# A change to a kernel

A Trainium2 kernel in Tile. Each change is traced through the code before it is run; then its result is given, and at the end why.

## The inputs

From the reference program:

~~~python
D_MODEL = 2048
BATCH = 1
SEQ = 256
DEPTH = 2
W_CONV = D_MODEL // 2
HEAD_DIM = 64
N_Q_HEADS = (D_MODEL // 2) // HEAD_DIM
N_KV_HEADS = N_Q_HEADS // 4
GQA_GROUP = N_Q_HEADS // N_KV_HEADS
W_ATT = N_Q_HEADS * HEAD_DIM
W_KV = N_KV_HEADS * HEAD_DIM
W_MIX = W_CONV + W_ATT
IN_SPLITS = [W_CONV, W_CONV, W_CONV, W_ATT, W_KV, W_KV, W_ATT]
W_IN = sum(IN_SPLITS)
CONV_WIDTH = 31
CONV_PAD = CONV_WIDTH // 2
WINDOW = 128
BLK = 128
NUM_BUCKETS = 32
MAX_DISTANCE = 128
PLE_DIM = 256
EPS = 1e-6
NEG = -1e30
DEPTH_2 = 1
D_MIX = D_MODEL
RWKV_HEAD = 64
RWKV_WIDTH = D_MIX // 2
RWKV_HEADS = RWKV_WIDTH // RWKV_HEAD
DECAY_LORA = 64
AAA_LORA = 64
GATE_LORA = 160
GN_EPS = 64e-5
QK_NOPE = 128
QK_ROPE = 64
V_HEAD = 128
MLA_WIDTH = D_MIX - RWKV_WIDTH
MLA_HEADS = MLA_WIDTH // V_HEAD
Q_LORA = 512
KV_LORA = 512
ROPE_THETA = 10000.0
Q_BLOCK = 128
D_FF = 5632
CONV_W = 3
NORM_EPS = 1e-6
NEG_INF = -1e30
D_IN = sum(IN_SPLITS_2)
_drawn_inputs = setup_inputs
def setup_inputs(seed=0):
    out = dict(first_inputs(seed))
    for name, value in second_inputs(seed + 1).items():
        if name != "x":
            out[name + "_2"] = value
    return out
def setup_inputs(seed=0):
    import zlib
    import numpy as np
    out = dict(_drawn_inputs(seed))
    spreads = {}
    factors = {'norm_g': 4.811,
     'conv_b': 3.686,
     'cln_g': 6.134,
     'cln_b': 7.198,
     'sink': 8.0,
     'pe_g': 3.612,
     'rwkv_w2_2': 32.399,
     'rwkv_k_k_2': 15.575,
     'rwkv_gn_w_2': 11.149,
     'rwkv_gn_b_2': 31.183,
     'mla_q_norm_g_2': 8.0,
     'mla_kv_norm_g_2': 5.586,
     'ffn_conv_b_2': 19.193,
     'rwkv_k_a_2': 3.38,
     'ffn_norm_g_2': 5.172}
    for name, (base, spread) in spreads.items():
        noise = np.random.default_rng([zlib.crc32(name.encode()), seed]).standard_normal(out[name].shape)
        drawn = base * np.exp(spread * noise) if base else spread * noise
        out[name] = jnp.asarray(drawn.astype(out[name].dtype))
    for name, factor in factors.items():
        out[name] = (out[name] * factor).astype(out[name].dtype)
    return out
~~~

## The kernel

This version passes the check below. Parts that the changes do not touch are left out, as marked.

~~~python
from contextlib import ExitStack
import numpy as np
import concourse.bass as bass
import concourse.tile as tile
from concourse import mybir
F32 = mybir.dt.float32
F32R = mybir.dt.float32r
I32 = mybir.dt.int32
AF = mybir.ActivationFunctionType
ALU = mybir.AluOpType
PSUM = bass.MemoryType.PSUM
DRAM = bass.MemoryType.DRAM
D = 2048
KD = D // 128
SEQ = 256
EPS = 1e-6
NEG = -1e30
NREL = 511
def _const_block():
    p = np.arange(128)
    f = np.arange(128)
    t = np.arange(64)
# ... lines 23 to 50 left out
_CB = _const_block()
# ... lines 52 to 55 left out
def _const_array():
    return np.ascontiguousarray(np.concatenate([v.astype(np.float32) for v in _CB.values()], axis=1))
# ... lines 58 to 72 left out
def bc(ap, n):
    p, x = ap.shape
    return ap.unsqueeze(1).to_broadcast([p, n, x])
class Kern:
    HP, RP = 1200, 6000
    def __init__(self, ctx, tc, A, out, dbg=None):
        self.ctx, self.tc, self.nc, self.A, self.out, self.dbg = ctx, tc, tc.nc, A, out, dbg
        pool = lambda name, bufs, **kw: ctx.enter_context(tc.tile_pool(name=name, bufs=bufs, **kw))
        self.cp = pool("cp", 1)
        self.xs = pool("xs", 8)
        self.wr = pool("wr", 4)
        self.wp = pool("wp", 3)
        self.pl = pool("pl", 3, space=PSUM)
        self.dr = pool("dr", 1, space=DRAM)
        self.uid = 0
        self.vcols = {}
    def nm(self, s):
        self.uid += 1
        return f"{s}_{self.uid}"
    def psum(self, kind, shape, name):
        if self.ph == "b" and kind == "tr":
            kind = "m"
        n = {"o": 1, "p": 1, "m": 1}.get(kind, 2)
        return self.ps.tile(shape, F32, tag=kind, bufs=n, name=self.nm(name))
    def behind(self, ins, other):
        self.tc.add_manual_dep(ins.ins, other.ins.name,
                               mybir.DependencyInfo(mybir.DependencyClass.NoSync, mybir.DependencyReason.DATA), reason="order")
    def dump(self, name, ap):
        if self.dbg and name in self.dbg:
            self.nc.sync.dma_start(self.dbg[name], ap)
    def dump_h(self, name):
        if self.dbg and name in self.dbg:
            for u in range(2):
                self.nc.sync.dma_start(self.dbg[name][:, 8 * u : 8 * u + 8, :], self.hT[u][:])
    def load_consts(self):
        nc, A = self.nc, self.A
        c = self.cp.tile([128, 256], F32, name="cblk")
        self.ident, self.ones = c[:, 0:128], c[:, 128:256]
        self.c = {"ident": self.ident, "ones": self.ones}
        with self.tc.high_priority(offset=20000):
            nc.sync.dma_start(self.ident, A["c_blk"][:, 0:128])
        nc.gpsimd.memset(self.ones, 1.0)
    def vec_cols(self, key, rows, pool=None, eng=None):
# ... lines 116 to 118 left out
        st = self.wk.tile([128, 128], F32, tag="vst", bufs=2, name=self.nm("vst"))
# ... lines 120 to 129 left out
        cols = (pool or self.cp).tile([128, n], F32, name=f"vc_{key}")
# ... lines 131 to 137 left out
    def rsqrt(self, in_ap, scale, eps, tag, pool=None, op1=ALU.add):
# ... lines 139 to 141 left out
        t = lambda s: self.w1.tile([p, n], F32, tag=f"rs{s}_{n}" + ("g" if tag == "rkg" else ""), name=self.nm("rs"))
        x, t1 = t("x"), t("t")
        y = pool.tile([p, n], F32, tag=tag, name=self.nm(tag))
# ... lines 145 to 153 left out
    def rs_cols(self, acc, scale, eps, tag, mul=None, pool=None):
# ... lines 155 to 161 left out
        if mul is not None:
            m = self.wk.tile([128, 2], F32, tag="rcm", name=self.nm("rcm"))
# ... lines 164 to 167 left out
    def bcast(self, rc, tag, pool=None):
        nc = self.nc
        if self.ph == "b":
            rx = self.wk.tile([128, 2, 128], F32, tag="ko", name=self.nm("rbx"))
        else:
            rx = self.w1.tile([128, 2, 128], F32, tag="rbx", name=self.nm("rbx"))
# ... lines 174 to 177 left out
        r = (pool or self.wk).tile([128, SEQ], F32, tag=tag, name=self.nm(tag))
        nc.scalar.copy(r[:], pt[:].rearrange("p b c -> p (b c)"))
        return r
    def slot(self, dt, name):
        return self.xs.tile([128, 8, SEQ], dt, tag="x8", name=self.nm(name))
    def new_split(self, n=2):
        return [self.slot(F32R, "xh") for _ in range(n)], [self.slot(F32R, "xl") for _ in range(n)]
    @staticmethod
    def at(T, k, n=None):
        t = T[k // 8]
        return t[:, k % 8, :] if n is None else t[:, k % 8 : k % 8 + n, :]
    def split_pair(self, S, kt, src):
        nc = self.nc
        h, l = self.at(S[0], kt, 2), self.at(S[1], kt, 2)
        nc.scalar.copy(h, src)
        nc.vector.tensor_tensor(l, src, h.bitcast(F32), ALU.subtract)
    def split_scaled(self, S, kt, src, g):
        nc = self.nc
        h, l = self.at(S[0], kt), self.at(S[1], kt)
        nc.scalar.activation(h, src, AF.Copy, scale=g)
        nc.vector.scalar_tensor_tensor(l, src, g, h.bitcast(F32), ALU.mult, ALU.subtract)
    def wsplit(self, src, shape):
        nc = self.nc
        hi = self.wp.tile(shape, F32R, tag="whi", name=self.nm("whi"))
        lo = self.wp.tile(shape, F32R, tag="wlo", name=self.nm("wlo"))
        nc.scalar.copy(hi[:], src)
        self.lo = nc.vector.tensor_tensor(lo[:], src, hi[:].bitcast(F32), ALU.subtract)
        return hi, lo
    def lin(self, w, row0, kts, c0, S, nt=2, tokens=False, pieces=None):
        nc = self.nc
        xh, xl = S
        ps = self.pl.tile([128, 2, SEQ], F32, tag="lin", name=self.nm("lin"))
        raws = []
        for b in range(0, len(kts), 4):
# ... lines 212 to 215 left out
            r = self.wr.tile([128, 4, 256], F32, tag="wraw", name=self.nm("wraw"))
            o = 0
            for p0, n in pieces or [(c0, nt * 128)]:
                src = w[row0 + ks[0] * 128 : row0 + (ks[-1] + 1) * 128, p0 : p0 + n]
                nc.sync.dma_start(r[:, : len(ks), o : o + n], src.rearrange("(k p) c -> p k c", p=128))
                o += n
            raws.append((r, ks))
            hp.__exit__(None, None, None)
        first, last = (0, kts[0]), (nt - 1, kts[-1])
# ... lines 225 to 240 left out
    def stat_new(self):
        if self.ph == "b":
            return {"n": 0, "acc": self.sqt()}
        return {"n": 0, "acc": self.wk.tile([128, 2, SEQ], F32, tag="acc", bufs=self.accb, name=self.nm("acc"))}
    def sqt(self):
        if self.ph == "b":
            return self.wk.tile([128, 2, SEQ], F32, tag="ko", name=self.nm("sq"))
        return self.w1.tile([128, 2, SEQ], F32, tag="sq", name=self.nm("sq"))
    def stat_add(self, st, src, scale_cols=None):
        nc = self.nc
        first = st["n"] == 0
        st["n"] += 1
        dst = st["acc"] if first else self.sqt()
        if scale_cols is None:
            nc.scalar.activation(dst[:], src, AF.Square)
        else:
            for t in range(2):
                nc.scalar.activation(dst[:, t, :], src[:, t, :], AF.Square, scale=scale_cols[t])
        if not first:
            nc.vector.tensor_tensor(st["acc"][:], st["acc"][:], dst[:], ALU.add)
    def load_x(self):
        nc, A = self.nc, self.A
        self.hT = [self.w1.tile([128, 8, SEQ], F32, name=f"hT{u}") for u in range(2)]
        x = A["x"][0]
        S = self.new_split()
# ... lines 266 to 268 left out
        sums = self.wk.tile([128, 2, 4], F32, tag="xsum", bufs=1, name="xsum")
# ... lines 270 to 274 left out
        for half, xr in enumerate(xrs):
            for pr in range(2):
                kt = half * 4 + pr * 2
                ps = self.psum(("tr", "sc")[pr], [128, 2, SEQ], "xt")
                for t in range(2):
                    for b in range(2):
# ... lines 281 to 287 left out
        for half, xr in enumerate(xrs):
            for b in range(2):
                sq = self.w1.tile([128, 2, SEQ], F32, tag="sq", name=self.nm("sq"))
                ins = nc.scalar.activation(sq[:].rearrange("p a c -> p (a c)"), xr[:, b, :], AF.Square, accum_out=sums[:, b, half : half + 1])
                self.behind(ins, last)
        rc = self.wk.tile([128, 2], F32, tag="rcm", name="rc0")
# ... lines 294 to 296 left out
    def bias_table(self):
        nc, A = self.nc, self.A
        rb = self.w1.tile([33, 16], F32, tag="rb", name="rb")
        oh = self.w1.tile([33, NREL], F32, tag="sq", name="oh")
# ... lines 301 to 303 left out
        ps = self.psum("o", [16, NREL], "bps")
        nc.tensor.matmul(ps[:], lhsT=rb[:], rhs=oh[:], start=True, stop=True)
        F = self.w1.tile([16, NREL], F32, tag="sg", name="bF")
        nc.vector.tensor_copy(F[:], ps[:])
        self.btab = self.dr.tile([16, 128, NREL], F32, name="btab")
        nc.gpsimd.dma_start(self.btab[:], F[:].unsqueeze(1).to_broadcast([16, 128, NREL]))
    def bias_src(self, h):
        flat = self.btab[h].rearrange("a b -> (a b)")
        n = 128 * (NREL - 1)
        return flat[127 : 127 + n].rearrange("(q c) -> q c", c=NREL - 1)[:, :384]
    def silu_pair(self, ps, r2, tag, bufs=2):
        nc = self.nc
        z = self.wk.tile([128, 2, SEQ], F32, tag=tag, bufs=bufs, name=self.nm("z"))
        nc.vector.tensor_tensor(z[:], ps[:], r2, ALU.mult)
        nc.scalar.activation(z[:], z[:], AF.Silu)
        return z
    def gated(self, pv, pg, r2, other):
        nc = self.nc
        sg = self.w1.tile([128, 2, SEQ], F32, tag="sg", name=self.nm("sg"))
        ap = self.wk.tile([128, 2, SEQ + 30], F32, tag="apad", bufs=4, name=self.nm("apad"))
# ... lines 324 to 333 left out
    def layer1(self, i, S, st):
# ... lines 335 to 343 left out
        cy = self.w1.tile([128, 8, SEQ], F32, tag="cy", name=self.nm("cy"))
        apads = []
        ps = []
        for j in range(8):
            ps.append(self.lin(w_in, 0, kall, (j % 2) * 1024 + j // 2 * 256, S))
            first = self.lo0
            if j % 2 == 0 and j > 0:
                apads.append(self.gated(*ps[j - 2 : j], r2, first))
                if (i, j) == (0, 2):
                    self.vectors(0)
        apads.append(self.gated(*ps[6:8], r2, None))
        V = self.v1[i]
        pk = self.lin(w_in, 0, kall, 4096, S)
        kT = self.w1.tile([128, 2, SEQ], F32, tag="sg", name=self.nm("kT"))
# ... lines 358 to 360 left out
        for h in range(2):
# ... lines 362 to 364 left out
            nc.scalar.copy(half(kl, 1 - h)[:, h], half(kl, h)[:, h].bitcast(F32))
        pv = self.lin(w_in, 0, kall, 4352, S, tokens=True)
        vd = self.w1.tile([128, 2, 4, 64], F32, tag="vd", name=self.nm("vd"))
        for b in range(2):
            nc.scalar.activation(vd[:, b].rearrange("p j c -> p (j c)"), pv[:, b, :], AF.Copy, scale=rc[:, b : b + 1])
        Y = self.new_split()
        tail = None
        for j in range(4):
            pq = self.lin(w_in, 0, kall, 3072 + j * 256, S)
            q = self.wk.tile([128, 2, SEQ], F32, tag="q", name=self.nm("q"))
            nc.vector.scalar_tensor_tensor(q[:], pq[:], 0.125, r2, ALU.mult, ALU.mult)
            qs = self.wk.tile([128, 4, SEQ], F32R, tag="qs", name=self.nm("qs"))
            qv = qs[:].rearrange("p (a b) c -> p b a c", b=2)
            for h in range(2):
                nc.scalar.copy(half(qv, h)[:, h], half(q, h))
                nc.vector.tensor_tensor(half(q, h), half(q, h), half(qv, h)[:, h].bitcast(F32), ALU.subtract)
                nc.scalar.copy(half(qv, 1 - h)[:, h], half(q, h))
            pb = self.lin(w_in, 0, kall, 4608 + j * 256, S, tokens=True)
            gz = self.wk.tile([128, 2, SEQ], F32, tag="gz", name=self.nm("gz"))
            for b in range(2):
                nc.scalar.activation(gz[:, b, :], pb[:, b, :], AF.Silu, scale=rc[:, b : b + 1])
            self.attend1(i, j, qs, vd, gz, Y)
            if j == 2:
                E = self.embed_new(i)
# ... lines 389 to 401 left out
        acc = self.wk.tile([128, 2, SEQ], F32, tag="acc", bufs=self.accb, name=self.nm("lnacc"))
        for c in range(0, 8, 2):
# ... lines 404 to 407 left out
            else:
                sq = self.w1.tile([128, 2, SEQ], F32, tag="sq", name=self.nm("sq"))
# ... lines 410 to 412 left out
        for j in range(4):
            pz = self.lin(w_in, 0, kall, 2048 + j * 256, S)
            zz = self.silu_pair(pz, r2, "s", 4)
            y = cy[:, 2 * j : 2 * j + 2, :]
            nc.vector.tensor_tensor(y, y, bc(rl[:], 2), ALU.mult)
# ... lines 418 to 433 left out
        X = self.new_split()
# ... lines 435 to 441 left out
        N = self.new_split()
        st2 = self.stat_new()
        gn = self.ng[i + 1]
        for j in range(8):
            ps = self.lin(A["w_pg"][i], 0, kall, j * 256, X)
            sg = self.w1.tile([128, 2, SEQ], F32, tag="sg", name=self.nm("sg"))
            nc.scalar.activation(sg[:], ps[:], AF.Sigmoid)
            e = self.wk.tile([128, 2, SEQ], F32, tag="q", name=self.nm("e"))
# ... lines 450 to 462 left out
    def attend1(self, i, j, q, vd, gz, Y):
        nc = self.nc
        sk = self.sink[i][:, 4 * j : 4 * j + 4]
        mx = self.wk.tile([128, 4, 2], F32, tag="mx", name=self.nm("mx"))
        den = self.wk.tile([128, 4, 2], F32, tag="den", name=self.nm("den"))
        ex = self.wk.tile([128, 4, 2], F32, tag="ex", name=self.nm("ex"))
        s4 = []
        for g in range(4):
            h = 4 * j + g
            bt = self.wk.tile([128, 384], F32, tag="bt", name=self.nm("bt"))
            nc.gpsimd.dma_start(bt[:], self.bias_src(h))
            ps = self.psum("sc", [128, 2, SEQ], "sc")
            for qb in range(2):
                for u in range(2):
                    nc.tensor.matmul(ps[:, qb, :], lhsT=q[:, g, qb * 128 : qb * 128 + 128], rhs=self.ks[u][:, j, :],
                                     start=(u == 0), stop=(u == 1))
            s = self.wk.tile([128, 2, SEQ], F32, tag="s", bufs=4, name=self.nm("s"))
            for qb in range(2):
                o = 128 * (1 - qb)
                nc.vector.tensor_tensor_reduce(s[:, qb, :], ps[:, qb, :], bt[:, o : o + SEQ], 1.0, sk[:, g : g + 1],
                                               ALU.add, ALU.max, mx[:, g, qb : qb + 1])
            s4.append(s)
        nc.vector.tensor_tensor(ex[:], sk.unsqueeze(2).to_broadcast([128, 4, 2]), mx[:], ALU.subtract)
        nc.vector.tensor_scalar(mx[:], mx[:], -1.0, None, ALU.mult)
# ... lines 487 to 494 left out
        for g in range(4):
# ... lines 496 to 500 left out
            pT = self.wk.tile([128, 2, SEQ], F32, tag="pT", name=self.nm("pT"))
# ... lines 502 to 506 left out
        on = self.wk.tile([128, 2, 4, 64], F32, tag="pT", name=self.nm("on"))
# ... lines 508 to 516 left out
    def embed_new(self, i):
        nc, A = self.nc, self.A
        pr = self.w1.tile([128, 2, 256], F32, tag="pr", name=self.nm("pr"))
        nc.gpsimd.dma_start(pr[:], A["p"][i, 0].rearrange("(b p) c -> p b c", p=128))
        ps = self.psum("tr", [128, 2, SEQ], "ppt")
        for t in range(2):
            for b in range(2):
                nc.tensor.transpose(ps[:, t, b * 128 : b * 128 + 128], pr[:, b, t * 128 : t * 128 + 128], self.ident)
        P = self.w1.tile([128, 4, SEQ], F32R, tag="pp", name=self.nm("pp"))
        nc.scalar.copy(P[:, 0:2, :], ps[:])
        nc.vector.tensor_tensor(P[:, 2:4, :], ps[:], P[:, 0:2, :].bitcast(F32), ALU.subtract)
        return {"P": P, "st": self.stat_new(), "tab": self.dr.tile([128, KD, SEQ], F32, name=f"etab{i}")}
    def embed_part(self, i, q, E):
# ... lines 530 to 532 left out
        for j in (2 * q, 2 * q + 1):
            pe = self.pl.tile([128, 2, SEQ], F32, tag="lin", name=self.nm("lin"))
# ... lines 535 to 537 left out
            ev = self.wk.tile([128, 2, SEQ], F32, tag="q", name=self.nm("ev"))
# ... lines 539 to 542 left out
    def embed_scale(self, E):
        return self.bcast(self.rs_cols(E["st"]["acc"], 1.0 / D, EPS, "rc")[:], "re", pool=self.w1)
    def shift_pair(self, ps, m, out):
        nc = self.nc
        n = ps.shape[1]
        pp = self.wk.tile([128, 2, SEQ + 1], F32, tag="pp", bufs=1, name=self.nm("pp"))
        nc.gpsimd.memset(pp[:, :, 0:1], 0.0)
        cur = pp[:, :n, 1 : SEQ + 1]
        nc.vector.tensor_tensor(cur, ps, bc(self.rr[:], n), ALU.mult)
        for t in range(n):
            nc.scalar.activation(out[t], pp[:, t, 1 : SEQ + 1], AF.Copy, scale=self.omu[:, m + t : m + t + 1])
            nc.vector.scalar_tensor_tensor(out[t], pp[:, t, 0:SEQ], self.mu[:, m + t : m + t + 1], out[t], ALU.mult, ALU.add)
    def t2(self, name, tag="t2"):
        return self.wk.tile([128, 2, SEQ], F32, tag=tag, bufs={"t2": 4, "kk": 2, "OT": 2}[tag], name=self.nm(name))
    def mixers(self, upto):
        nc, A = self.nc, self.A
        w = A["w_in_2"][0]
        kall = list(range(KD))
        X = self.X2
        v2 = lambda ap: ap.rearrange("(k p) -> k p", p=128)
        o1 = CB["dup"][0]
        cb = self.w1.tile([128, o1 - 256], F32, name="cblk2")
        nc.gpsimd.dma_start(cb[:], A["c_blk"][:, 256:o1])
        for k, (o, n) in CB.items():
            if 256 <= o < o1:
                self.c[k] = cb[:, o - 256 : o - 256 + n]
        self.kdr = [self.dr.tile([128, 3, 2, SEQ], F32, name=f"kdr{G}") for G in range(4)]
        self.ydr = self.dr.tile([128, 8, SEQ], F32, name="ydr")
        va = self.vb
        omka = self.cp.tile([128, 8], F32, name="omka")
        nc.vector.tensor_scalar(omka[:], va["ka"], -1.0, 1.0, ALU.mult, ALU.add)
        self.omka = omka
        self.mu = self.vcols["c"][:, 0:27]
        self.omu = self.w1.tile([128, 27], F32, name="omu")
        nc.vector.tensor_scalar(self.omu[:], self.mu, -1.0, 1.0, ALU.mult, ALU.add)
        ps = self.lin(w, 0, kall, 3072, X)
        hw = self.sqt()
        self.hwz = self.w1.tile([128, SEQ], F32, name="hwz")
        self.hg = self.w1.tile([128, 2, SEQ], F32, name="hg")
        self.shift_pair(ps[:], 24, [hw[:, 0, :], hw[:, 1, :]])
        nc.scalar.activation(self.hwz[0:64, :], hw[0:64, 0, :], AF.Tanh)
        nc.scalar.copy(self.hwz[64:128, :], hw[64:128, 0, :])
        nc.scalar.activation(self.hg[:, 0, :], hw[:, 1, :], AF.Sigmoid)
        ps = self.lin(w, 0, kall, None, X, nt=1, pieces=[(3296, 64), (4384, 64)])
        kpe = self.wk.tile([128, SEQ], F32, tag="r", bufs=1, name="kpe")
        self.shift_pair(ps[:, 0:1, :], 26, [kpe[:]])
        nc.gpsimd.memset(self.hg[0:32, 1, :], 0.0)
        nc.scalar.activation(self.hg[32:64, 1, :], kpe[32:64, :], AF.Sigmoid)
        self.bigs = self.make_bigs()
        self.lob, self.lo_ = (self.w1.tile([128, 16, 64], F32, name=n) for n in ("lob", "lo"))
        self.xoc = self.w1.tile([128, 8, 32], F32, name="xoc")
        MT, CQ = 1, 3
        for G in range(4):
            if G == CQ:
                self.mla_inputs(w, X)
            if G == MT:
                self.mla_tables(kpe)
            self.rkv_lin(G, w, X)
            with self.tc.high_priority(offset=self.RP):
                P = self.rwkv_prepare(G)
            if G > 0:
                with self.tc.high_priority(offset=self.RP):
                    self.rwkv_chunks(G - 1, last)
            last = P
        with self.tc.high_priority(offset=self.RP):
            self.rwkv_chunks(3, last)
        if CQ == 4:
            self.mla_inputs(w, X)
        cq, ck = self.cqk
        self.mla_s = self.slot(F32, "mla"), self.slot(F32, "mla")
        Ym = [self.slot(F32R, "yh")], [self.slot(F32R, "yl")]
        for hp in range(4):
            self.mla_pair(hp, cq, ck, Ym)
        wo = A["w_out_2"][0]
        Yr = [self.slot(F32R, "yh")], [self.slot(F32R, "yl")]
        h2 = [self.slot(F32, "h2") for _ in range(2)]
        rf = self.bcast(self.rfc[:], "rq", pool=self.w1)
        for u in range(2):
            nc.gpsimd.dma_start(h2[u][:], self.hdr[:, 8 * u : 8 * u + 8, :])
            for k in range(8):
                nc.vector.scalar_tensor_tensor(h2[u][:, k, :], h2[u][:, k, :], self.fg[:, 8 * u + k : 8 * u + k + 1], rf[:],
                                               ALU.mult, ALU.mult)
        def load_y(G):
            yt = self.sqt()
            nc.gpsimd.dma_start(yt[:], self.ydr[:, 2 * G : 2 * G + 2, :])
            self.split_pair(Yr, 2 * G, yt[:])
        for j in range(8):
            ps = self.lin(wo, 1024, list(range(8)), j * 256, Ym)
            hh = self.at(h2, 2 * j, 2)
            nc.vector.tensor_tensor(hh, hh, ps[:], ALU.add)
        for G in range(3):
# ... lines 634 to 643 left out
        self.x2 = self.dr.tile([128, KD, SEQ], F32, name="x2")
# ... lines 645 to 677 left out
    def head_scale(self, sq, scale, eps, op1, kind, tag):
        nc = self.nc
        ss = self.psum(kind, [128, 2, 2, 2], "ss")
        for b in range(2):
            for t in range(2):
                nc.tensor.matmul(ss[:, b, t, :], lhsT=sq[:, t, b * 128 : b * 128 + 128], rhs=self.c["hsel"],
                                 start=True, stop=True)
        rk = self.rsqrt(ss[:].rearrange("p b t h -> p (b t h)"), scale, eps, "rk" + tag, op1=op1)
        rv = rk[:].rearrange("p (b t h) -> p b t h", b=2, t=2)
# ... lines 687 to 694 left out
    def rkv_lin(self, G, w, X):
        nc, V = self.nc, self.vb
        for u, c0 in enumerate((1024, 0, 2048)):
            ps = self.lin(w, 0, list(range(KD)), c0 + G * 256, X)
            m0 = c0 // 128 + 2 * G
            o = self.wk.tile([128, 2, SEQ], F32, tag="ko", name=self.nm("ko"))
            self.shift_pair(ps[:], m0, [o[:, 0, :], o[:, 1, :]])
            nc.gpsimd.dma_start(self.kdr[G][:, u], o[:])
    def rwkv_prepare(self, G):
        nc, A, V = self.nc, self.A, self.vb
        C = float(np.exp(-0.5))
        col = lambda key, t: V[key][:, 2 * G + t : 2 * G + t + 1]
        pck = lambda ap: ap.rearrange("p a (c t) -> p (a c) t", t=64)
        krv = [self.wk.tile([128, 2, SEQ], F32, tag=t, bufs=1 if t == "r_" else 2, name=self.nm(t)) for t in ("k_", "r_", "v_")]
# ... lines 709 to 711 left out
        la = self.wk.tile([128, 256], F32, tag="la", bufs=1, name=self.nm("la"))
        nc.gpsimd.dma_start(la[0:64, :], A["rwkv_w2_2"][0][:, G * 256 : G * 256 + 256])
        nc.gpsimd.dma_start(la[64:128, :], A["rwkv_a2_2"][0][:, G * 256 : G * 256 + 256])
        pw = self.psum("p", [128, 2, SEQ], "pw")
        for t in range(2):
            nc.tensor.matmul(pw[:, t, :], lhsT=la[0:64, t * 128 : t * 128 + 128], rhs=self.hwz[0:64, :], start=True, stop=True)
        sg, cum = (self.wk.tile([128, 2, SEQ], F32, tag="cum", name=self.nm("cum")) for _ in range(2))
        for t in range(2):
            nc.scalar.activation(sg[:, t, :], pw[:, t, :], AF.Sigmoid, bias=col("w0", t))
        pa_ = self.psum("p", [128, 2, SEQ], "pa")
        for t in range(2):
            nc.tensor.matmul(pa_[:, t, :], lhsT=la[64:128, t * 128 : t * 128 + 128], rhs=self.hwz[64:128, :], start=True, stop=True)
        sa = self.t2("sa")
        for t in range(2):
            nc.scalar.activation(sa[:, t, :], pa_[:, t, :], AF.Sigmoid, bias=col("a0", t))
        for t in range(2):
            nc.vector.tensor_tensor_scan(cum[:, t, :], self.again[:], sg[:, t, :], 0.0, ALU.mult, ALU.add)
        e1 = self.wk.tile([128, 8, 65], F32, tag="e1", bufs=1, name=self.nm("e1"))
        nc.gpsimd.memset(e1[:, :, 0:1], 1.0)
        nc.scalar.activation(e1[:, :, 1:65], pck(cum[:]), AF.Exp, scale=-C)
        pend = self.wk.tile([128, 8, 1], F32, tag="pend", name=self.nm("pend"))
        nc.scalar.copy(pend[:], e1[:, :, 64:65])
        e2 = self.t2("e2")
        nc.scalar.activation(e2[:], cum[:], AF.Exp, scale=C)
        kk = self.t2("kk", "kk")
        sq = self.t2("sq")
        for t in range(2):
            nc.scalar.activation(kk[:, t, :], kt[:, t, :], AF.Copy, scale=col("kk", t))
        nc.scalar.activation(sq[:], kk[:], AF.Square)
        pb = self.head_scale(sq, 1.0, 1e-24, ALU.max, "p", "t2")
        nc.vector.tensor_tensor(kk[:], kk[:], pb[:], ALU.mult)
        AR = self.wk.tile([128, 8, 2, 64], F32, tag="AR", name=self.nm("AR"))
        Aq, Rq = AR[:, :, 0, :], AR[:, :, 1, :]
        nc.vector.scalar_tensor_tensor(Aq, pck(kk[:]), -1.0, e1[:, :, 0:64], ALU.mult, ALU.mult)
        nc.vector.tensor_tensor(kk[:], kk[:], sa[:], ALU.mult)
        nc.vector.tensor_tensor(kk[:], kk[:], e2[:], ALU.mult)
        bd = self.bigs[6]
        for h in range(2):
            hs = slice(64 * h, 64 * h + 64)
            nc.scalar.copy(bd[hs, :, hs], pck(kk[:])[hs])
        nc.vector.tensor_tensor(Rq, pck(rt), e1[:, :, 1:65], ALU.mult)
        AB = pck(self.t2("AB")[:])
        XOc = self.xoc[32 * (G % 2) :]
        par = 64 * (G % 2)
        LB = self.heads(self.lob, par)
        for u in range(2):
            us = slice(4 * u, 4 * u + 4)
            pg = self.psum("p", [128, 4, 2, 64], "pg")
            for c in range(4):
                nc.tensor.matmul(pg[:, c], lhsT=bd[:, 4 * u + c, :], rhs=AR[:, 4 * u + c], start=True, stop=True)
            nc.vector.tensor_tensor(AB[:, us], pg[:, :, 0, :], bc(self.c["m_d32"], 4), ALU.mult)
            for h in range(2):
                o = 64 * h
                nc.scalar.copy(XOc[o : o + 32, us], pg[o : o + 32, :, 0, 32:64])
                self.masked(LB[:, h, u], pg[o : o + 64, :, 1, :], "m_incl", h)
        Tc, Tt = self.tri_inverse(G, AB)
        for t in range(2):
            nc.scalar.activation(sq[:, t, :], sa[:, t, :], AF.Identity, scale=col("ka", t),
                                 bias=self.omka[:, 2 * G + t : 2 * G + t + 1])
        nc.vector.tensor_tensor(kt, kt, sq[:], ALU.mult)
        for t in range(2):
            nc.vector.scalar_tensor_tensor(sq[:, t, :], rt[:, t, :], col("rk", t), kt[:, t, :], ALU.mult, ALU.mult)
        pbn = self.psum("p", [128, 2, SEQ], "pbn")
        for t in range(2):
            nc.tensor.matmul(pbn[:, t, :], lhsT=self.c["blk64"], rhs=sq[:, t, :], start=True, stop=True)
        bv = self.wk.tile([128, 2, SEQ], F32, tag="bv", name=self.nm("bv"))
        nc.vector.tensor_tensor(bv[:], vt, pbn[:], ALU.mult)
        nc.vector.tensor_tensor(kt, kt, e2[:], ALU.mult)
        return dict(V=vt, B=kk[:], K=kt, AR=AR, LO=self.lob[par : par + 64], bv=bv, XOc=XOc, Tc=Tc, Tt=Tt, pend=pend)
    @staticmethod
    def heads(X, p0):
        return X[p0 : p0 + 64].rearrange("p (c u h) t -> p h u c t", c=4, u=2)
    def masked(self, out, ps, mask, h):
        m = self.c[mask][64 * h : 64 * h + 64].unsqueeze(1).to_broadcast([64, 4, 64])
        self.nc.vector.tensor_tensor(out, ps, m, ALU.mult)
    def tri_inverse(self, G, AB):
        nc = self.nc
        xd = self.dr.tile([32, 32, 32], F32, tag=f"xd{G}", name=self.nm("xd"))
        td = self.dr.tile([32, 8, 4, 32], F32, tag=f"td{G}", name=self.nm("td"))
        small = lambda s, tag="tri": self.wk.tile([128, 8, 32], F32, tag=tag, name=self.nm(s))
        Lc = small("Lc")
        nc.vector.tensor_tensor(Lc[:], AB[:, :, 0:32], AB[:, :, 32:64], ALU.add)
        nc.scalar.dma_start(xd[:].rearrange("(c q) j i -> (q j) c i", q=4), Lc[:])
        L = self.wk.tile([128, 768], F32, tag="L", bufs=1, name=self.nm("L"))
        L0, L1 = L[:, 0:512].rearrange("p (j i) -> p j i", i=32), L[:, 512:768].rearrange("p (j i) -> p j i", i=16)
        for q in range(4):
            qs = slice(32 * q, 32 * q + 32)
            nc.scalar.dma_start(L0[qs], xd[:, 0:16, :])
            nc.scalar.dma_start(L1[qs], xd[:, 16:32, 16:32])
        T, tmp = small("T"), small("Tt")
        o, n = CB["tinit"]
        nc.gpsimd.dma_start(T[:], self.A["c_blk"][:, o : o + n].rearrange("p (c i) -> p c i", c=8))
# ... lines 804 to 806 left out
            tj = T[:, 0:n, j : j + 1].to_broadcast([128, n, m])
            nc.vector.tensor_tensor(tmp[:, 0:n, 0:m], lj, tj, ALU.mult)
            nc.vector.tensor_tensor(T[:, 0:n, j + 1 : 32], T[:, 0:n, j + 1 : 32], tmp[:, 0:n, 0:m], ALU.add)
        for q in range(4):
            nc.scalar.dma_start(td[:, :, q, :], T[32 * q : 32 * q + 32, :, :])
        Tc, Tt = small("Tc", "trc"), small("Ttr", "trc")
        nc.scalar.dma_start(Tc[:], td[:].rearrange("(c h) e q i -> (h e q) c i", h=4))
        nc.vector.transpose(Tt[:], Tc[:])
        return Tc, Tt
    def rwkv_chunks(self, G, P):
        nc, A, V = self.nc, self.A, self.vb
        col = lambda key, t: V[key][:, 2 * G + t : 2 * G + t + 1]
        pck = lambda ap: ap.rearrange("p a (c t) -> p (a c) t", t=64)
        uc = lambda ap: ap.rearrange("p (u c) t -> p u c t", u=2)
        L1, L3, RV, RT, XO, bd, _ = self.bigs
        LO = self.lo_
        AR, Tc, Tt, pend, XOc = (P[k] for k in ("AR", "Tc", "Tt", "pend", "XOc"))
        pd = self.wk.tile([64, 16, 1], F32, tag="pd", name=self.nm("pd"))
        for h in range(2):
            hs = slice(64 * h, 64 * h + 64)
            nc.scalar.copy(pd[:].rearrange("p (c u h) t -> p h u c t", c=4, u=2)[:, h], uc(pend[hs]))
            nc.scalar.copy(bd[hs, :, hs], pck(P["K"])[hs])
            nc.scalar.copy(self.heads(L1, 0)[:, h], uc(AR[hs, :, 0, :]))
            nc.scalar.copy(self.heads(RT, 0)[:, h], uc(AR[hs, :, 1, :]))
        nc.scalar.copy(LO[0:64], P["LO"])
        for key, dst, p0 in (("V", RV, 64), ("B", L3, 0), ("K", L3, 64)):
            for u in range(2):
                pt = self.psum("sc", [64, 4, 128], "ptn")
                for c in range(4):
                    nc.tensor.transpose(pt[:, c, :], pck(P[key])[:, 4 * u + c, :], self.ident)
                nc.scalar.copy(self.heads(dst, p0)[:, :, u].rearrange("p h c t -> p c h t"),
                               pt[:].rearrange("p c (h t) -> p c h t", h=2))
        for u in range(2):
            pg = self.psum("sc", [128, 4, 2, 64], "pg")
            for c in range(4):
                nc.tensor.matmul(pg[:, c], lhsT=bd[:, 4 * u + c, :], rhs=AR[:, 4 * u + c], start=True, stop=True)
            for h in range(2):
                o = 64 * h
                self.masked(self.heads(LO, 64)[:, h, u], pg[o : o + 64, :, 1, :], "m_incl", h)
                self.masked(self.heads(L1, 64)[:, h, u], pg[o : o + 64, :, 0, :], "m_strict", h)
        for h in range(0, 128, 64):
            nc.scalar.copy(XO[h : h + 32, :, h + 32 : h + 64], XOc[h : h + 32])
        pz = self.psum("sc", [128, 8, 32], "pz")
        for c in range(8):
            nc.tensor.matmul(pz[:, c, :], lhsT=XO[:, c, :], rhs=Tt[:, c, :], start=True, stop=True)
        T0 = self.heads(RT, 64)
        for h in range(2):
            for q in range(0, 64, 32):
                nc.scalar.copy(T0[q : q + 32, h, :, :, q : q + 32], uc(Tc[64 * h + q : 64 * h + q + 32]))
        for h in range(0, 128, 64):
            nc.scalar.copy(XO[h + 32 : h + 64, :, h : h + 32], pz[h + 32 : h + 64])
        pz = self.psum("sc", [128, 8, 32], "pz")
        for c in range(8):
            nc.tensor.matmul(pz[:, c, :], lhsT=XO[:, c, :], rhs=Tc[:, c, :], start=True, stop=True)
        for h in range(2):
            nc.scalar.copy(T0[0:32, h, :, :, 32:64], uc(pz[64 * h : 64 * h + 32]))
        Y = self.t2("Y", "OT")[:].rearrange("p b (a v) -> p b a v", v=64)
        small = lambda tag, p=64, **kw: self.wk.tile([p, 4, 64], F32, tag=tag, name=self.nm(tag), **kw)
        for c in range(4):
            es = range(4 * c, 4 * c + 4)
            now, nxt = slice(4 * c, 4 * c + 4), slice(4 * c + 4, 4 * c + 8)
            rows = slice(64, 128) if c == 0 else slice(0, 128)
            pr = self.psum("sc", [64, 4, 64], "pch")
            for a, e in enumerate(es):
                nc.tensor.matmul(pr[:, a, :], lhsT=L1[rows, e, :], rhs=RV[rows, e, :], start=True, stop=True)
            po = self.psum("o", [64, 4, 64], "po")
            if c > 0:
                for a, e in enumerate(es):
                    nc.tensor.matmul(po[:, a, :], lhsT=RT[0:64, e, :], rhs=RV[0:64, e, :], start=(a == 0), stop=False)
            R = small("ch", 128)
            nc.scalar.copy(R[64:128], pr[:])
            pu = self.psum("sc", [64, 4, 64], "pch")
            for a, e in enumerate(es):
                nc.tensor.matmul(pu[:, a, :], lhsT=RT[64:128, e, :], rhs=R[64:128, a, :], start=True, stop=True)
            nc.scalar.copy(RV[0:64, now, :], pu[:])
            if c < 3:
                pn = self.psum("sc", [64, 4, 64], "pch")
                for a, e in enumerate(es):
                    nc.tensor.matmul(pn[:, a, :], lhsT=L3[:, e, :], rhs=RV[:, e, :], start=True, stop=True)
            for a, e in enumerate(es):
                nc.tensor.matmul(po[:, a, :], lhsT=LO[:, e, :], rhs=RV[:, e, :], start=(c == 0 and a == 0), stop=(a == 3))
            if c < 3:
                pe = lambda sl: pd[:, sl].to_broadcast([64, 4, 64])
                if c == 0:
                    nc.vector.tensor_tensor(RV[0:64, nxt, :], pn[:], pe(now), ALU.mult)
                else:
                    nc.vector.tensor_tensor(RV[0:64, nxt, :], pn[:], pe(now), ALU.mult)
                    nc.vector.tensor_tensor(RV[0:64, nxt, :], RV[0:64, nxt, :], SP[:], ALU.add)
                if c < 2:
                    SP = small("SP", bufs=1)
                    nc.vector.tensor_tensor(SP[:], RV[0:64, nxt, :], pe(nxt), ALU.mult)
            nc.scalar.copy(Y[64 * (c % 2) : 64 * (c % 2) + 64, c // 2], po[:])
        f2 = lambda ap: ap.rearrange("p b a v -> p (b a) v")
        per = lambda ap: ap.unsqueeze(2).to_broadcast([128, 8, 64])
        mean = self.wk.tile([128, 8], F32, tag="gm", name=self.nm("gm"))
        nc.vector.tensor_reduce(mean[:], f2(Y), axis=mybir.AxisListType.X, op=ALU.add)
        nc.vector.tensor_scalar(mean[:], mean[:], -1.0 / 64, None, ALU.mult)
        nc.vector.tensor_tensor(f2(Y), f2(Y), per(mean[:]), ALU.add)
        sq = self.t2("sq", "OT")
        nc.scalar.activation(sq[:], Y.rearrange("p b a v -> p b (a v)"), AF.Square)
        var = self.wk.tile([128, 8], F32, tag="gm", name=self.nm("gm"))
        nc.vector.tensor_reduce(var[:], sq[:].rearrange("p b (a v) -> p (b a) v", v=64), axis=mybir.AxisListType.X, op=ALU.add)
        rs = self.rsqrt(var[:], 1.0 / 64, 64e-5, "rkg")
        nc.vector.tensor_tensor(f2(Y), f2(Y), per(rs[:]), ALU.mult)
        pt = self.psum("o", [128, 2, SEQ], "pgn")
        for t in range(2):
            for b in range(2):
                nc.tensor.transpose(pt[:, t, b * 128 : b * 128 + 128], Y[:, b, 2 * t : 2 * t + 2, :].rearrange("p a v -> p (a v)"),
                                    self.ident)
        OT = sq
        for t in range(2):
            nc.scalar.activation(OT[:, t, :], pt[:, t, :], AF.Identity, scale=col("gw", t), bias=col("gb", t))
        nc.vector.tensor_tensor(OT[:], OT[:], P["bv"][:], ALU.add)
        ga = self.wk.tile([128, 2, 256], F32, tag="ga", bufs=1, name=self.nm("ga"))
        nc.gpsimd.dma_start(ga[:, 0, :], A["rwkv_g2_2"][0][0:128, G * 256 : G * 256 + 256])
        nc.gpsimd.dma_start(ga[0:64, 1, :], A["rwkv_g2_2"][0][96:160, G * 256 : G * 256 + 256])
        pg = self.psum("o", [128, 2, SEQ], "pgt")
        for t in range(2):
            for u, n in ((0, 128), (1, 64)):
                nc.tensor.matmul(pg[:, t, :], lhsT=ga[0:n, u, t * 128 : t * 128 + 128], rhs=self.hg[0:n, u, :],
                                 start=(u == 0), stop=(u == 1))
        nc.vector.tensor_tensor(OT[:], OT[:], pg[:], ALU.mult)
        nc.gpsimd.dma_start(self.ydr[:, 2 * G : 2 * G + 2, :], OT[:])
    def make_bigs(self):
        out = []
        for _ in range(2):
            sl = self.slot(F32, "big")
            v = sl[:].rearrange("p a c -> p (a c)").rearrange("p (u e t) -> p u e t", u=2, t=64)
            out += [v[:, 0], v[:, 1]]
        self.nc.gpsimd.memset(out[3][96:128, :, 0:32], 0.0)
        for u in range(3):
            out.append(self.w1.tile([128, 8, 128], F32, name=f"big{u}")[:])
            self.nc.gpsimd.memset(out[4 + u], 0.0)
        self.again = self.w1.tile([128, SEQ], F32, name="again")
        self.nc.gpsimd.memset(self.again[:], 1.0)
        self.nc.gpsimd.memset(self.again[:].rearrange("p (c t) -> p c t", t=64)[:, :, 0:1], 0.0)
        return out
    def rope_tables(self):
        nc, A = self.nc, self.A
        sl = self.w1.tile([128, 4, SEQ], F32, name="rope")
        t1, t2 = (self.wk.tile([128, 2, SEQ], F32, tag="ko", name=self.nm("ko")) for _ in range(2))
        pi = t1[:, 0, :].bitcast(I32)
        nc.gpsimd.dma_start(pi, A["positions_2"].to_broadcast([128, SEQ]))
        ang, k = t1[:, 1, :], t2[:, 0, :]
        nc.vector.tensor_copy(ang, pi)
        nc.vector.tensor_scalar(ang, ang, self.c["invf"], None, ALU.mult)
        out = []
        for u, q, add in ((0, 0.25, float(np.pi / 2)), (1, 0.0, 0.0)):
            x = sl[:, u, :]
            nc.vector.tensor_scalar(k, ang, float(1 / (2 * np.pi)), q, ALU.mult, ALU.add)
            nc.vector.tensor_scalar(k, k, 12582912.0, None, ALU.add)
            nc.vector.tensor_scalar(k, k, -12582912.0, None, ALU.add)
            src = ang
            for cst in (6.28125, 0.0019350051879882812, 3.0199159819567e-07):
                nc.vector.scalar_tensor_tensor(x, k, -cst, src, ALU.mult, ALU.add)
                src = x
            if add:
                nc.vector.tensor_scalar(x, x, add, None, ALU.add)
            nc.vector.tensor_scalar(x, x, 3.1415925, -3.1415925, ALU.min, ALU.max)
            nc.scalar.activation(x, x, AF.Sin)
            out.append(x)
        return out + [sl[:, 2:4, :]]
    def rawk(self, w, c0, n, k0, nk):
        r = self.wr.tile([128, nk, n], F32, tag="wraw", name=self.nm("wraw"))
        self.nc.sync.dma_start(r[:], w[k0 * 128 : (k0 + nk) * 128, c0 : c0 + n].rearrange("(k p) c -> p k c", p=128))
        return r
    def mm3(self, ps, parts):
        nc = self.nc
        n = len(parts)
        for i, (lh, ll, rh, rl) in enumerate(parts):
            nc.tensor.matmul(ps, lhsT=lh, rhs=rh, start=(i == 0), stop=False)
            nc.tensor.matmul(ps, lhsT=lh, rhs=rl, start=False, stop=False)
            nc.tensor.matmul(ps, lhsT=ll, rhs=rh, start=False, stop=(i == n - 1))
    def mla_tables(self, kpe):
# ... lines 981 to 984 left out
        t1, tk = (self.wk.tile([128, 2, SEQ], F32, tag="ko", name=self.nm("ko")) for _ in range(2))
        dup = t1[:, 0, 0:128]
        nc.gpsimd.dma_start(dup, self.A["c_blk"][:, CB["dup"][0] : CB["dup"][0] + 128])
        pk = self.psum("m", [128, 2, SEQ], "pkr")
        nc.tensor.matmul(pk[:, 0, :], lhsT=dup, rhs=kpe[:], start=True, stop=True)
        kd = t1[:, 1, :]
        nc.scalar.copy(kd, pk[:, 0, :])
        nc.tensor.matmul(pk[:, 1, :], lhsT=self.c["rot"], rhs=kd, start=True, stop=True)
        nc.vector.tensor_tensor(tk[:, 0, :], pk[:, 0, :], cos, ALU.mult)
        nc.vector.tensor_tensor(tk[:, 1, :], pk[:, 1, :], sin, ALU.mult)
# ... lines 995 to 999 left out
    def mla_pair(self, hp, cq, ck, Y):
# ... lines 1001 to 1008 left out
        def part(c0, n):
            out = []
            for r in raws:
                hi, lo = self.wsplit(r[:, :, :, c0 : c0 + n], [128, 2, 2, n])
                out += [(hi[:, k], lo[:, k]) for k in range(2)]
            return out
        ps = self.pl.tile([128, 2, SEQ], F32, tag="lin", name=self.nm("lin"))
        W = part(0, 128)
# ... lines 1017 to 1019 left out
        W = part(128, 64)
        ps = self.pl.tile([128, 2, SEQ], F32, tag="lin", name=self.nm("lin"))
        both = lambda ap: ap.rearrange("p h c -> p (h c)")
        self.mm3(ps[:, 0, :], [(both(W[k][0]), both(W[k][1]), cq[0][:, k, :], cq[1][:, k, :]) for k in range(4)])
        nc.vector.tensor_tensor(qp[:, 0, :], ps[:, 0, :], self.rq[:], ALU.mult)
        pr = self.psum("m", [128, SEQ], "pr")
        nc.tensor.matmul(pr[:], lhsT=self.c["rot"], rhs=qp[:, 0, :], start=True, stop=True)
        nc.vector.tensor_tensor(qp[:, 1, :], pr[:], sin, ALU.mult)
        nc.vector.tensor_tensor(qp[:, 0, :], qp[:, 0, :], cos, ALU.mult)
        nc.vector.tensor_tensor(qp[:, 0, :], qp[:, 0, :], qp[:, 1, :], ALU.add)
        W = []
# ... lines 1031 to 1034 left out
        ps = self.pl.tile([128, 2, SEQ], F32, tag="lin", name=self.nm("lin"))
# ... lines 1036 to 1039 left out
        ps = self.pl.tile([128, 2, SEQ], F32, tag="lin", name=self.nm("lin"))
# ... lines 1041 to 1047 left out
        for h in range(2):
# ... lines 1049 to 1051 left out
            st = self.wk.tile([128, 4], F32, tag="mst", name=self.nm("mst"))
            for qb in range(2):
                n = 128 * (qb + 1)
                qs = slice(qb * 128, qb * 128 + 128)
                nc.tensor.matmul(ps[:, qb, 0:n], lhsT=qn[:, h, qs], rhs=kn[:, h, 0:n], start=True, stop=False)
                nc.tensor.matmul(ps[:, qb, 0:n], lhsT=qp[:, 0, qs], rhs=kz[:, h, 0:n], start=False, stop=True)
                nc.vector.tensor_tensor_reduce(s[:, qb, 0:n], ps[:, qb, 0:n], self.c["causal"][:, 256 - n : 256], 1.0, -3e38,
                                               ALU.add, ALU.max, st[:, qb : qb + 1])
# ... lines 1060 to 1075 left out
            hs = slice(h * 128, h * 128 + 128)
            nc.tensor.matmul(po[:, 0:128], lhsT=vn[:, 0, hs], rhs=pT[:, 0, 0:128], start=True, stop=True)
            nc.tensor.matmul(po[:, 128:256], lhsT=vn[:, 0, hs], rhs=pT[:, 0, 128:256], start=True, stop=False)
            nc.tensor.matmul(po[:, 128:256], lhsT=vn[:, 1, hs], rhs=pT[:, 1, 128:256], start=False, stop=True)
            nc.scalar.copy(yp[:, h, :], po[:])
        self.split_pair(Y, 2 * hp, yp)
    def ffn(self):
# ... lines 1083 to 1086 left out
        for t0, t1 in ((0, 32), (32, 44)):
            rows = [(f"w{k}", A["ffn_conv_w_2"][0][k, t0 * 128 : t1 * 128].rearrange("(k p) -> k p", p=128)) for k in range(3)]
            rows.append(("b", A["ffn_conv_b_2"][0][t0 * 128 : t1 * 128].rearrange("(k p) -> k p", p=128)))
            cvec.append(self.vec_cols(f"ff{t0}", rows))
        cv = lambda key, t: cvec[t // 32][key][:, t % 32 : t % 32 + 1]
        r2 = bc(self.rx[:], 2)
        self.hT = [self.w1.tile([128, 8, SEQ], F32, name=f"hF{u}") for u in range(2)]
        for u in range(2):
            nc.gpsimd.dma_start(self.hT[u][:], self.x2[:, 8 * u : 8 * u + 8, :])
        fin = {"n": 0, "acc": self.w1.tile([128, 2, SEQ], F32, tag="facc", name="facc")}
# ... lines 1097 to 1099 left out
        for part, nt in enumerate((16, 14, 14)):
            Z = self.new_split()
            for j in range(0, nt, 2):
                c = t0 + j
                pg = self.lin(wg, 0, kall, c * 128, self.XF)
                gp = self.wk.tile([128, 2, SEQ + 2], F32, tag="gp", name=self.nm("gp"))
                nc.gpsimd.memset(gp[:, :, 0:2], 0.0)
                nc.vector.tensor_tensor(gp[:, :, 2 : SEQ + 2], pg[:], r2, ALU.mult)
                y = self.wk.tile([128, 2, SEQ], F32, tag="fy", name=self.nm("fy"))
# ... lines 1109 to 1113 left out
                sg = self.wk.tile([128, 2, SEQ], F32, tag="fs", name=self.nm("fs"))
# ... lines 1115 to 1147 left out
    def phase(self, name):
        st = ExitStack()
        self.ph = name
        self.accb = 1 if name == "b" else 2
        self.wk = st.enter_context(self.tc.tile_pool(name="wk" + name, bufs=2))
        self.w1 = st.enter_context(self.tc.tile_pool(name="w1" + name, bufs=1))
        self.ps = st.enter_context(self.tc.tile_pool(name="ps" + name, bufs=2, space=PSUM))
        return st
    def run(self, upto=99):
        self.load_consts()
        with self.phase("a"):
            if self.block1(upto):
                return
        with self.phase("b"):
            self.mixers(upto)
        if upto == 2:
            return
        with self.phase("c"):
            self.ffn()
    def vectors(self, i):
        nc, A = self.nc, self.A
        v2 = lambda ap: ap.rearrange("(k p) -> k p", p=128)
        def conv_cols(c4):
            res = self.vec_cols(f"cw{i}{c4}", [(str(c), A["conv_w"][i][:, c * 128 : c * 128 + 128])
                                               for c in range(4 * c4, 4 * c4 + 4)], pool=self.w1)
            return [res[str(c)] for c in range(4 * c4, 4 * c4 + 4)]
        cw = conv_cols(0)
        if i == 0:
# ... lines 1176 to 1181 left out
            fa = self.cp.tile([128, KD], F32, name="fa")
            nc.vector.tensor_tensor(fa[:], a["fg"], a["ag"], ALU.mult)
            self.ng = [None, a["g1"], fa[:]]
            for l in range(2):
                V = {"pe_g": a[f"pe{l}"], "conv_b": a[f"cb{l}"], "cln_g": (a["lg0"], b["lg1"])[l], "cln_b": b[f"lb{l}"]}
                self.v1.append(V)
                sk = self.cp.tile([128, 16], F32, name=f"sink{l}")
                nc.gpsimd.dma_start(sk[:], A["sink"][l : l + 1, :].to_broadcast([128, 16]))
                self.sink.append(sk)
            self.bias_table()
        else:
# ... lines 1193 to 1203 left out
    def block1(self, upto):
        nc = self.nc
        self.v1, self.sink = [], []
        self.ks = [self.w1.tile([128, 4, SEQ], F32R, name=f"k{u}") for u in "hl"]
        S, st = self.load_x()
        self.hdr = self.dr.tile([128, KD, SEQ], F32, name="hdr")
        for i in range(2):
# ... lines 1211 to 1213 left out
            if upto <= i:
                return True
        rfc = self.rs_cols(st["acc"], 1.0 / D, EPS, "rfc", pool=self.cp)
        rac = self.rs_cols(self.stf["acc"], 1.0 / D, EPS, "rac", mul=rfc[:])
        self.rrc = self.cp.tile([128, 2], F32, name="rrc")
# ... lines 1219 to 1222 left out
CONSTS = {"c_blk": _const_array, "c_onehot": _bucket_onehot}
_INS = ["x", "p", "norm_g", "w_in", "conv_w", "conv_b", "cln_g", "cln_b", "sink", "rel_bias", "w_out", "w_pe", "pe_g",
# ... lines 1225 to 1228 left out
def kernel(**inputs):
# ... lines 1230 to 1237 left out
    for key, a in arrays.items():
        A[key[3:-5]] = nc.dram_tensor(key, a.shape, mybir.dt.from_np(a.dtype), kind="ExternalInput").ap()
    out = nc.dram_tensor("out_0_dram", (1, SEQ, D), F32, kind="ExternalOutput").ap()
    with tile.TileContext(nc, schedule_with_timeline_sim=True) as tc, ExitStack() as ctx:
        Kern(ctx, tc, A, out).run()
    r = run_bass_kernel_spmd(nc, [arrays], core_ids=[0])
    return r.results[0]["out_0_dram"]
~~~

## The check

Each version is built for the chip and then run in the instruction-level simulator with its race detector on. The run must end, and the outputs must be finite and agree with the reference within bounds. A version can fail by a data race, a semaphore race, a deadlock, NaN or inf, wrong values, a read of memory that it has not written, or a refusal by the build. The simulator fills memory that was never written with NaN and refuses most reads of bytes that still belong to an earlier tile. Tile gives a tile its slot at its first write; tiles of one tag take their slots in the order in which the code first writes them, while other ready work may be reordered; a deadlock over slots is found when the kernel is built. The race detector takes semaphore waits and drains, with what follows from them, as order. Queue order serves between TensorE's matmuls and transposes, except in the row-tile case below; on another engine it does not order a compute instruction's write after an earlier compute instruction's read, whatever the distance. It also counts as data races, when nothing orders them, two engines on one PSUM bank and 32-partition quadrant, reads included; two matmuls from different row tiles of one tiling mode into one bank and quadrant; and two Pool instructions in which different Q7 cores both read or both write the same 16 partitions, the cores being counted from each operand's start partition. A wait on an engine's compute instruction covers its earlier compute instructions. Most reads of SBUF or PSUM bytes last written under another tensor's name are refused, padding included.

## Change 1, to the kernel above

~~~diff
--- before.py
+++ after.py
@@ -590,7 +590,6 @@
         nc.scalar.activation(self.hg[32:64, 1, :], kpe[32:64, :], AF.Sigmoid)
         self.bigs = self.make_bigs()
         self.lob, self.lo_ = (self.w1.tile([128, 16, 64], F32, name=n) for n in ("lob", "lo"))
-        self.xoc = self.w1.tile([128, 8, 32], F32, name="xoc")
         MT, CQ = 1, 3
         for G in range(4):
             if G == CQ:
@@ -751,7 +750,7 @@
             nc.scalar.copy(bd[hs, :, hs], pck(kk[:])[hs])
         nc.vector.tensor_tensor(Rq, pck(rt), e1[:, :, 1:65], ALU.mult)
         AB = pck(self.t2("AB")[:])
-        XOc = self.xoc[32 * (G % 2) :]
+        XOc = self.wk.tile([128, 8, 32], F32, tag="XOc", name=self.nm("XOc"))
         par = 64 * (G % 2)
         LB = self.heads(self.lob, par)
         for u in range(2):
@@ -844,22 +843,24 @@
                 o = 64 * h
                 self.masked(self.heads(LO, 64)[:, h, u], pg[o : o + 64, :, 1, :], "m_incl", h)
                 self.masked(self.heads(L1, 64)[:, h, u], pg[o : o + 64, :, 0, :], "m_strict", h)
-        for h in range(0, 128, 64):
-            nc.scalar.copy(XO[h : h + 32, :, h + 32 : h + 64], XOc[h : h + 32])
-        pz = self.psum("sc", [128, 8, 32], "pz")
-        for c in range(8):
-            nc.tensor.matmul(pz[:, c, :], lhsT=XO[:, c, :], rhs=Tt[:, c, :], start=True, stop=True)
+        pz = self.psum("sc", [64, 8, 32], "pz")
+        for h in range(2):
+            for c in range(8):
+                nc.tensor.matmul(pz[32 * h : 32 * h + 32, c, :], lhsT=XOc[64 * h : 64 * h + 32, c, :], rhs=Tt[64 * h : 64 * h + 32, c, :],
+                                 start=True, stop=True)
         T0 = self.heads(RT, 64)
         for h in range(2):
             for q in range(0, 64, 32):
                 nc.scalar.copy(T0[q : q + 32, h, :, :, q : q + 32], uc(Tc[64 * h + q : 64 * h + q + 32]))
-        for h in range(0, 128, 64):
-            nc.scalar.copy(XO[h + 32 : h + 64, :, h : h + 32], pz[h + 32 : h + 64])
-        pz = self.psum("sc", [128, 8, 32], "pz")
-        for c in range(8):
-            nc.tensor.matmul(pz[:, c, :], lhsT=XO[:, c, :], rhs=Tc[:, c, :], start=True, stop=True)
         for h in range(2):
-            nc.scalar.copy(T0[0:32, h, :, :, 32:64], uc(pz[64 * h : 64 * h + 32]))
+            nc.scalar.copy(XO[96:128, h], pz[32 * h : 32 * h + 32])
+        pz = self.psum("sc", [32, 2, 8, 32], "pz")
+        for h in range(2):
+            for c in range(8):
+                e = 4 * (c % 4) + 2 * (c // 4) + h
+                nc.tensor.matmul(pz[:, h, c, :], lhsT=XO[96:128, h, c, :], rhs=RT[96:128, e, 32:64], start=True, stop=True)
+        for h in range(2):
+            nc.scalar.copy(T0[0:32, h, :, :, 32:64], uc(pz[:, h]))
         Y = self.t2("Y", "OT")[:].rearrange("p b (a v) -> p b a v", v=64)
         small = lambda tag, p=64, **kw: self.wk.tile([p, 4, 64], F32, tag=tag, name=self.nm(tag), **kw)
         for c in range(4):
@@ -934,9 +935,10 @@
             v = sl[:].rearrange("p a c -> p (a c)").rearrange("p (u e t) -> p u e t", u=2, t=64)
             out += [v[:, 0], v[:, 1]]
         self.nc.gpsimd.memset(out[3][96:128, :, 0:32], 0.0)
-        for u in range(3):
+        out.append(self.w1.tile([128, 2, 8, 32], F32, name="xo")[:])
+        for u in range(2):
             out.append(self.w1.tile([128, 8, 128], F32, name=f"big{u}")[:])
-            self.nc.gpsimd.memset(out[4 + u], 0.0)
+            self.nc.gpsimd.memset(out[5 + u], 0.0)
         self.again = self.w1.tile([128, SEQ], F32, name="again")
         self.nc.gpsimd.memset(self.again[:], 1.0)
         self.nc.gpsimd.memset(self.again[:].rearrange("p (c t) -> p c t", t=64)[:, :, 0:1], 0.0)
~~~

### Trace

1. The hunks, in order.
- Hunk 1 removes `self.xoc` ([128, 8, 32] in `w1`).
- Hunk 2 makes `XOc` a fresh `wk` tile, tag "XOc", [128, 8, 32] fp32, 2 slots by the pool's default.
- Hunk 3a removes the copy `XOc` → `XO`. The first `pz` becomes [64, 8, 32], tag "sc", filled by 16 matmuls with 32 contraction rows. `lhsT` is `XOc[64h:64h+32]`, `rhs` is `Tt[64h:64h+32]`, the output is `pz[32h:32h+32]`.
- Hunk 3b copies `pz[32h:32h+32]` to `XO[96:128, h]`. The second `pz` becomes [32, 2, 8, 32], tag "sc". Its 16 matmuls read `XO[96:128, h, c, :]` and `RT[96:128, e, 32:64]` in place of `Tc`. The last copy reads `uc(pz[:, h])`.
- Hunk 4 makes `bigs[4]` a tile "xo" [128, 2, 8, 32] with no memset; `bigs[5]` and `bigs[6]` keep theirs.

2. Who writes `XOc` before it is read? In `rwkv_prepare`, `nc.scalar.copy(XOc[o : o + 32, us], ...)` runs with o = 0, 64 and us = 0:4, 4:8. That writes partitions 0–31 and 64–95, all 8 columns. The new matmuls read `XOc[0:32, c]` and `XOc[64:96, c]`, c = 0..7, exactly the written bytes. Partitions 32–63 and 96–127 are never read.

3. Can the "XOc" slots deadlock? The code order is prepare(0), prepare(1), chunks(0), prepare(2), chunks(1), prepare(3), chunks(2), chunks(3). Tile G=0 takes slot 0 and G=1 takes slot 1. G=2 needs the slot of G=0, whose last reader is in chunks(0), written earlier in the code. G=3 needs that of G=1, read last in chunks(1), also earlier. Two slots carry two live tiles, so no cycle arises.

4. SBUF space per partition. `w1` loses `xoc` (8·32·4 = 1024 B) and one big (8·128·4 = 4096 B), and gains "xo" (2·8·32·4 = 2048 B): −3072 B. `wk` gains 2·1024 = 2048 B. The net is −1024 B. PSUM: the first `pz` is 1024 B and the second is 2·8·32·4 = 2048 B, one bank each, within the existing size of "sc".

5. `make_bigs` indices. After the two slots `out` has entries 0–3, "xo" is 4, and u = 0, 1 append entries 5 and 6, which `out[5 + u]` zeroes. The unpacking `L1, L3, RV, RT, XO, bd, _` still finds seven entries. `bd` in chunks is entry 5 and `self.bigs[6]` in prepare is entry 6; both get their zeros. The removed memset set zeros only in the old `XO`, whose block structure is no longer used.

6. First `pz` group, operands. For h = 0 both operands start at partition 0 and the output at 0: tile position (0, 0). For h = 1 both operands start at 64 and the output at 32: tile position (64, 32). The Trainium skill, "TensorE: Matmul & The Clock Gate", states that the row position comes from the operands' start partition and the column position from the output's, at 0/32/64/96. Both positions satisfy that.

7. Do those matmuls collide? The last matmul of h = 0 (c = 7) and the first of h = 1 (c = 0) are neighbours on TensorE, from row tiles 0 and 64, into one bank. Queue order does not serve across row tiles of one tiling mode. The check counts a race only for one bank and one quadrant. h = 0 writes partitions 0–31 (quadrant 0) and h = 1 writes 32–63 (quadrant 1). The Trainium skill, "PSUM — Partial Sum Buffer", warns from the vendor's guide that different row tiles cannot share a bank at once, but its measured collision case is per bank × quadrant, which is the check's unit. The slice `pz[32 * h : 32 * h + 32, c, :]` keeps the two row tiles in separate quadrants. Within one h all matmuls share a row tile, so queue order holds. Each has `start=True, stop=True`, so clearing the written-bits loses no partial sum.

8. Values of the first group. In the old code `XO[h:h+32, c, h+32:h+64]` held `XOc`, the other rows and columns relevant to the read outputs being zero. Output rows h+32..h+63 were therefore `XOc_h.T @ Tt[h:h+32]`. From G = 1 on, rows h+32..h+63 also held columns h..h+31, which feed only unread output rows. The new `pz[32h:32h+32, c]` is `XOc[64h:64h+32, c].T @ Tt[64h:64h+32, c]`, the same product.

9. `XO` writes and reads. `nc.scalar.copy(XO[96:128, h], pz[32h:32h+32])` has shapes [32, 8, 32] on both sides, moving partitions 0 or 32 to 96. ScalarE may read PSUM and write SBUF, and both operands start on a quadrant boundary. It writes both h and all c on 96–127, which is all that `XO[96:128, h, c, :]` reads. Partitions 0–95 of "xo" stay unwritten and unread. Tile orders the rewrite at G+1 after the matmul reads of G.

10. Is `RT[96:128, e, 32:64]` equal to the old `Tc[64h+32:64h+64, c]`? `heads` splits the 16 entries as "(c u h)", so e = 4·c′ + 2·u + h. `uc` splits the 8 entries as "(u c)", so c = 4u + c′. The copy with q = 32 writes `T0[32:64, h, u, c′, 32:64]`, which is `RT[96:128, e, 32:64]`, from `Tc[64h+32:64h+64, 4u+c′]`. The new index is `4*(c%4) + 2*(c//4) + h`. For h = 0, c = 0 gives e = 0. For h = 0, c = 5 gives c′ = 1, u = 1, e = 6. For h = 1, c = 7 gives 12 + 2 + 1 = 15. All match. Those copies precede the matmuls in the code, under the same tile name, and Tile adds the wait.

11. Second `pz` group. The old output rows h..h+31 included `XO[h+32:h+64, :, h:h+32].T @ Tc[h+32:h+64]`, and rows h..h+31 of `XO` were zero in those columns. The new product is the same. All 16 matmuls use tile position (96, 0): one row tile, one bank, quadrant 0, in queue order, each [32, 32] with its own start flag. Start partition 96 is among the positions listed in step 6. The final copy reads `uc(pz[:, h])`, [32, 2, 4, 32], into `T0[0:32, h, :, :, 32:64]` of the same shape, every column written.

12. Slot reuse in "sc" (2 slots). The first `pz` takes the slot of `pg` for u = 0 and the second takes that of u = 1. `pr` at c = 0 takes the first `pz`'s slot after the ScalarE copies of step 9. Each new tile waits for the release of the old one, which depends on all its accessors, so earlier matmuls from other row tiles are finished by way of their readers. No cycle is added. The removed `XO` copy carried only waits for its own data.

13. Weighing. No unwritten read, index fault, space growth or slot cycle was found. The riskiest new access is the pair of row tiles 0 and 64 writing one bank, closed by `pz[32 * h : 32 * h + 32, c, :]`. Next is tile position (96, 0), which the listed positions allow. The version is expected to pass.

Verdict before the run: it passes the check (chance of passing: 80 in 100).

### Result

The version passed the check.

## Why change 1 passed

A near version failed with a data race:

~~~text
PsumBankConflict: PSUM bank conflict (core 0): PE WRITE(pz_1734_13679) and the earlier PE WRITE(pz_1734_13679) both use PSUM bank 5, partitions 0-31, and nothing orders them: the earlier instruction is PE instruction #9046 and engine PE is only synchronized with PE instructions through #9028. PSUM collision: two Tensor Engine matmuls from different row tiles (stationary operands at SBUF partitions 0 and 64, tiling mode 32x32) write the same PSUM bank quadrant (partitions 0-31 and 0-31) without ordering. The PE array runs different row tiles of one tiling mode concurrently; on trn2 this is NRT error 1004 (PSUM_COLLISION) at 4 or more fp32 columns per matmul and silently wrong sums at 1-2 colu [cut]
~~~

From that version to this one:

~~~diff
--- before.py
+++ after.py
@@ -844,8 +844,8 @@
                 self.masked(self.heads(LO, 64)[:, h, u], pg[o : o + 64, :, 1, :], "m_incl", h)
                 self.masked(self.heads(L1, 64)[:, h, u], pg[o : o + 64, :, 0, :], "m_strict", h)
-        pz = self.psum("sc", [32, 2, 8, 32], "pz")
+        pz = self.psum("sc", [64, 8, 32], "pz")
         for h in range(2):
             for c in range(8):
-                nc.tensor.matmul(pz[:, h, c, :], lhsT=XOc[64 * h : 64 * h + 32, c, :], rhs=Tt[64 * h : 64 * h + 32, c, :],
+                nc.tensor.matmul(pz[32 * h : 32 * h + 32, c, :], lhsT=XOc[64 * h : 64 * h + 32, c, :], rhs=Tt[64 * h : 64 * h + 32, c, :],
                                  start=True, stop=True)
         T0 = self.heads(RT, 64)
@@ -853,5 +853,6 @@
             for q in range(0, 64, 32):
                 nc.scalar.copy(T0[q : q + 32, h, :, :, q : q + 32], uc(Tc[64 * h + q : 64 * h + q + 32]))
-        nc.scalar.copy(XO[96:128], pz[:])
+        for h in range(2):
+            nc.scalar.copy(XO[96:128, h], pz[32 * h : 32 * h + 32])
         pz = self.psum("sc", [32, 2, 8, 32], "pz")
         for h in range(2):
~~~

The most fragile place is the first `pz` group in `rwkv_chunks`. For h = 0 `lhsT` is `XOc[0:32, c, :]` and for h = 1 it is `XOc[64:96, c, :]`, so the two halves run on row tiles 0 and 64. By the check's rule, TensorE queue order does not serve across row tiles of one tiling mode in one bank and quadrant, and two such matmuls count as a race when nothing orders them.

The near version wrote `pz[:, h, c, :]` of a [32, 2, 8, 32] tile: 2048 B, one bank, both h on partitions 0–31. Its message names exactly that: stationary operands at partitions 0 and 64, bank 5, partitions 0-31 twice, nothing ordering them. This version writes `pz[32 * h : 32 * h + 32, c, :]`, so h = 1 lands on partitions 32–63, another quadrant. The split copy `XO[96:128, h]` follows from the new layout.

The second group keeps `pz[:, h, c, :]` safely, since both operands start at 96 for both h. The kernel before the change used one 128-row matmul per c through the zeroed `XO`.

The message goes by quadrant; the Trainium skill, "PSUM — Partial Sum Buffer", quotes the vendor's guide forbidding different row tiles one bank at once. Separate quadrants of one bank on a chip: not run.

The trace in hindsight. Step 7 decided it: it found row tiles 0 and 64 writing one bank and closed the race with the slice that puts them in quadrants 0 and 1. The near version's message confirms that this slice separates pass from failure. The pass settles that the build accepts tile position (96, 0), the doubt of step 13, and that the simulator accepts the ScalarE move from partitions 0 or 32 to 96. Step 4 called the new tiles within the existing size of "sc" without quoting a line; the printed `pg` [128, 4, 2, 64], 2048 B, supports it.

To carry over. When a 128-row matmul is split into 32-row matmuls whose operands start at different partitions, check that no two row tiles of one tiling mode write the same PSUM bank and quadrant with nothing ordering them, because TensorE queue order does not separate them. A different offset along the free dimension of one bank does not help.
